# A change to a kernel

A Trainium2 kernel in raw Bass. Each change is traced through the code before it is run; then its result is given, and at the end why.

## The inputs

From the reference program:

~~~python
D_MODEL = 1024
BATCH = 1
SEQ = 512
DEPTH = 2
HGRN_HEADS = 4
HGRN_KEY = 128
HGRN_VAL = 128
HGRN_KW = HGRN_HEADS * HGRN_KEY
HGRN_VW = HGRN_HEADS * HGRN_VAL
HGRN_CHUNK = 64
POOL_WINDOWS = (2, 4, 8, 16)
POOL_GROUP = 128
POOL_WIDTH = POOL_GROUP * len(POOL_WINDOWS)
FOX_HEADS = 16
FOX_HEAD_DIM = 64
FOX_WIDTH = FOX_HEADS * FOX_HEAD_DIM
FOX_BLOCK = 128
EVEN_IN = 2 * HGRN_KW + 2 * HGRN_VW + 2 * POOL_WIDTH
EVEN_MIX = HGRN_VW + POOL_WIDTH
ODD_IN = 4 * FOX_WIDTH + FOX_HEADS
N_EVEN = (DEPTH + 1) // 2
N_ODD = DEPTH // 2
EPS = 1e-6
N_MIXERS = 3
CHUNK = 64
D_FF = 2816
LN_EPS = 1e-5
NORM_EPS = 1e-6
DN_ALPHA = (2 * DEPTH) ** 0.25
DN_BETA = (8 * DEPTH) ** -0.25
GLA_HEADS = 4
GLA_DK = D_MODEL // (2 * GLA_HEADS)
GLA_DV = D_MODEL // GLA_HEADS
GLA_KEY = GLA_HEADS * GLA_DK
GLA_VAL = GLA_HEADS * GLA_DV
GLA_RANK = 16
GLA_TAU = 16.0
GLA_SPLITS = (GLA_KEY, GLA_KEY, GLA_VAL, GLA_VAL, GLA_RANK)
RET_HEADS = 4
RET_DK = D_MODEL // RET_HEADS
ROPE_BASE = 10000.0
def setup_inputs(seed=0):
    out = dict(first_inputs(seed))
    for name, value in second_inputs(seed + 1).items():
        if name != "x":
            out[name + "_2"] = value
    return out
def setup_inputs(seed=0):
    import zlib
    import numpy as np
    out = dict(_drawn_inputs(seed))
    spreads = {}
    factors = {'hgrn_lb': 6.727,
     'hgrn_onorm_g': 6.816,
     'pool_scale': 7.462,
     'fox_qnorm_g': 8.0,
     'fox_knorm_g': 8.0,
     'gla_b_gate_2': 6.227,
     'gla_norm_g_2': 8.0,
     'ret_norm_g_2': 8.0}
    for name, (base, spread) in spreads.items():
        noise = np.random.default_rng([zlib.crc32(name.encode()), seed]).standard_normal(out[name].shape)
        drawn = base * np.exp(spread * noise) if base else spread * noise
        out[name] = __import__('jax').numpy.asarray(drawn.astype(out[name].dtype))
    for name, factor in factors.items():
        out[name] = (out[name] * factor).astype(out[name].dtype)
    return out
~~~

## The kernel

This version passes the check below. Parts that the changes do not touch are left out, as marked.

~~~python
from collections import defaultdict
from contextlib import ExitStack, contextmanager
import numpy as np
import concourse.bass as bass
from concourse import mybir
F32 = mybir.dt.float32
F32R = mybir.dt.float32r
I32 = mybir.dt.int32
ALU = mybir.AluOpType
ACT = mybir.ActivationFunctionType
AX = mybir.AxisListType.X
P = 128
T = 512
NT = T // P
D = 1024
KD = D // P
PIECE = 2048
SLOTS = 3
DFF = 2816
NH = 4
FOX_H = 16
DH = 64
EPS = 1e-6
LN_EPS = 1e-5
ALPHA = 4.0 ** 0.25
NEG = -1e30
CREDIT = 512
LEVELS = (1, 2, 4, 8, 16, 32, 64)
def _columns():
    at, out = 0, {}
    for name, n in (("ident", P), ("ones", P), ("block_ones", P), ("level", P * len(LEVELS)),
                    ("chunk_causal", P), ("causal_add", P), ("reset128", T), ("reset64", T),
                    ("pool_on", 16), ("pool_w", 4), ("pool_head", 64)):
        out[name] = (at, n)
        at += n
    return out, at
COLS, NCOLS = _columns()
def constant_tables():
    c = np.zeros((P, NCOLS), np.float32)
    def put(name, a):
        c[:, COLS[name][0]:COLS[name][0] + COLS[name][1]] = a
# ... lines 42 to 67 left out
    def __init__(self, prog, value, loop):
        self.prog, self.value, self.loop = prog, value, loop
class Progress:
    def __init__(self, k, name, eng, inc=1, credit=0):
        self.k, self.name, self.eng, self.inc = k, name, eng, inc
        self.sem = k.sem("s_" + name)
        self.n = credit
        self.seen = {}
        k.progs.append(self)
    def wait(self, *tokens):
        for t in tokens:
            if isinstance(t, str):
                self.k.wait_noted(self, t)
            elif isinstance(t, (list, tuple)):
                self.wait(*t)
            elif t is not None:
                self.k.wait_token(self, t)
class Kernel:
    def __init__(self, nc, ctx, counts):
        self.nc, self.ctx, self.counts = nc, ctx, counts
        self.loop, self.progs, self.noted, self.found = None, [], {}, {}
    def sem(self, name):
        return self.ctx.enter_context(self.nc.semaphore(name))
    def wait_token(self, me, t):
        L = self.loop
# ... lines 93 to 121 left out
    def prog(self, name):
        return next(p for p in self.progs if p.name == name)
    @contextmanager
    def rounds(self, name, n, pieces):
        L = Loop(self, name, n, pieces)
        with self.nc.Fori(0, n) as i:
            L.i = i
            self.loop = L
            yield i
            self.loop = None
        L.end()
        self.weights.end_loop(n, pieces)
class Loop:
    def __init__(self, k, name, n, pieces):
        self.k, self.name, self.n, self.pieces = k, name, n, pieces
        known = k.counts.get(name)
        self.dry = known is None
        self.pers = {} if self.dry else known["per"]
        self.last = {} if self.dry else known["last"]
        self.start = defaultdict(int, {p.name: p.n for p in k.progs})
    def per(self, prog):
        return self.pers.get(prog.name, 0)
    def end(self):
        per = {p.name: p.n - self.start[p.name] for p in self.k.progs}
        last = {a: [(t.prog.name, t.value - self.start[t.prog.name]) for t in b]
                for a, b in self.k.noted.items() if b and b[0].loop is self}
        if not self.dry:
            assert per == self.pers and last == self.last, self.name
        self.k.found[self.name] = {"per": per, "last": last}
        self.pers = per
        for p in self.k.progs:
            p.n = self.start[p.name] + self.n * per[p.name]
class Weights:
    def __init__(self, k, raw, hi, lo):
        self.k, self.raw, self.hi, self.lo = k, raw, hi, lo
        self.loaded = [k.sem(f"s_loaded{s}") for s in range(SLOTS)]
        self.rounded = [k.sem(f"s_rounded{s}") for s in range(SLOTS)]
        self.split = [k.sem(f"s_split{s}") for s in range(SLOTS)]
        for s in range(SLOTS):
            k.nc.vector.sem_inc(self.split[s], 1)
        self.n = {what: [0] * SLOTS for what in ("load", "convert", "use")}
    def number(self, what, s, k=1, plus=0):
        L, n = self.k.loop, self.n[what][s]
        if L is None:
            return n * k + plus
        return L.i * (L.pieces.count(s) * k) + (n * k + plus)
    def end_loop(self, n, pieces):
        for what in self.n:
            for s in range(SLOTS):
                self.n[what][s] += (n - 1) * pieces.count(s)
    def load(self, s, halves):
        self.n["load"][s] += 1
        sp = self.k.nc.sync
        sp.wait_ge(self.split[s], self.number("load", s))
        for dst, src in halves:
            sp.dma_start(dst, src).then_inc(self.loaded[s], 16)
    def convert(self, s, gate=None):
        self.n["convert"][s] += 1
        k, nc = self.k, self.k.nc
        if gate is None:
            nc.scalar.wait_ge(self.loaded[s], self.number("convert", s, k=32))
        else:
            nc.gpsimd.wait_ge(self.loaded[s], self.number("convert", s, k=32))
            po = k.prog("pool")
            po.wait("gate")
            raw = self.raw[:, s, :].rearrange("p (c n) -> p c n", n=D)
            ins = nc.gpsimd.tensor_tensor(raw, raw, gate.unsqueeze(1).broadcast_to((P, 2, D)), ALU.mult)
            ins.then_inc(po.sem, 1)
            po.n += 1
            k.prog("act").wait(Token(po, po.n, k.loop))
        k.prog("act").wait(f"used{s}")
        nc.scalar.activation(self.hi[:, s, :], self.raw[:, s, :], ACT.Copy).then_inc(self.rounded[s], 1)
        nc.vector.wait_ge(self.rounded[s], self.number("convert", s))
        nc.vector.tensor_tensor(self.lo[:, s, :], self.raw[:, s, :], self.hi[:, s, :].bitcast(F32),
                                ALU.subtract).then_inc(self.split[s], 1)
    def use(self, s):
        self.n["use"][s] += 1
        self.k.nc.tensor.wait_ge(self.split[s], self.number("use", s, plus=1))
def build(nc, a, counts):
    with ExitStack() as ctx:
        k = Kernel(nc, ctx, counts)
        emit(nc, ctx, k, a)
        return k.found
def emit(nc, ctx, k, a):
    def sb(name, shape, dt=F32, c=ctx):
        return c.enter_context(nc.sbuf_tensor(name, shape, dt))
    psum = ctx.enter_context(nc.psum_tensor("psum", [P, 8, T], F32))
    bank = [psum[:, b, :] for b in range(8)]
# ... lines 210 to 213 left out
    oh_hi, oh_lo = sb("oh_hi", [P, 2, T], F32R), sb("oh_lo", [P, 2, T], F32R)
# ... lines 215 to 221 left out
    stat = sb("stat", [P, NT, 24])
    def const(name, lo=0, n=None):
        at, size = COLS[name]
        return consts[:, at + lo:at + lo + (size - lo if n is None else n)]
    ident, ones = const("ident"), const("ones")
    PE = Progress(k, "pe", nc.tensor, credit=CREDIT)
    SC = Progress(k, "act", nc.scalar, credit=CREDIT)
    VE = Progress(k, "dve", nc.vector, credit=CREDIT)
    PO = Progress(k, "pool", nc.gpsimd, credit=CREDIT)
    SP = Progress(k, "sp", nc.sync)
    for e in (PE, SC, VE, PO):
        e.eng.sem_inc(e.sem, CREDIT)
    W = k.weights = Weights(k, w_raw, w_hi, w_lo)
    def do(e, ins, note=None):
        ins.then_inc(e.sem, e.inc)
        e.n += e.inc
        t = Token(e, e.n, k.loop)
        if note:
            k.noted[note] = [t]
        return t
    def note(name, *tokens):
        k.noted[name] = [t for t in tokens if t is not None]
    queues = {}
    def dma(name, out, in_, eng=None):
        if name not in queues:
            queues[name] = Progress(k, "dma_" + name, eng or nc.gpsimd, inc=16)
        q = queues[name]
        return do(q, q.eng.dma_start(out, in_))
    def act(out, in_, func, *waits, **kw):
        SC.wait(*waits)
        return do(SC, nc.scalar.activation(out, in_, func, **kw))
    def tt(out, x, y, op, *waits, e=VE):
        e.wait(*waits)
        return do(e, e.eng.tensor_tensor(out, x, y, op))
    def ts(out, x, s1, s2, op0, op1, *waits, e=VE):
        e.wait(*waits)
        if s2 is None:
            return do(e, e.eng.tensor_scalar(out, x, s1, None, op0))
        return do(e, e.eng.tensor_scalar(out, x, s1, s2, op0, op1))
    def stt(out, x, s, y, op0, op1, *waits):
        VE.wait(*waits)
        return do(VE, nc.vector.scalar_tensor_tensor(out, x, s, y, op0, op1))
    def recip(out, x, *waits):
        VE.wait(*waits)
        return do(VE, nc.vector.reciprocal(out, x))
    def enter_scratch():
        for e in (SC, VE, PO):
            e.wait("scratch")
    def wait_apart(*tokens):
        VE.wait(*tokens, "spare")
        do(VE, nc.vector.memset(spare[:], 0.0), "spare")
    mult, add, sub = ALU.mult, ALU.add, ALU.subtract
    def three(out, ws, wl, xs, xl, first, last):
        nc.tensor.matmul(out, ws, xs, start=first, stop=False)
        nc.tensor.matmul(out, ws, xl, start=False, stop=False)
        return nc.tensor.matmul(out, wl, xs, start=False, stop=last)
    def project(s, c, b, last=True):
        PE.wait(f"bank{b}", "h7")
        for kk in range(KD):
            w = slice(kk * 256 + c * P, kk * 256 + (c + 1) * P)
            ins = three(bank[b][:], w_hi[:, s, w], w_lo[:, s, w], h_hi[:, kk, :], h_lo[:, kk, :],
                        kk == 0, kk == KD - 1)
        if last:
            return do(PE, ins, f"used{s}")
        return do(PE, ins)
# ... lines 287 to 299 left out
    def project_pair(s, b0, b1):
        for _ in project_steps(s, b0, b1):
            pass
        return k.noted["project"][0]
    def project_tokens(s, banks, c0=0, n=256, last=True):
        per = T // n
        done = []
# ... lines 307 to 321 left out
        return done
    def split_oh(c, value, *waits, hi=oh_hi, lo=oh_lo, free="oh"):
        t1 = act(hi[:, c, :], value, ACT.Copy, free, *waits)
        t2 = tt(lo[:, c, :], value, hi[:, c, :].bitcast(F32), sub, t1)
        return t2
    def out_step(s, ready, scale=1.0, order=(0, 1), hi=oh_hi, lo=oh_lo, free="oh", then=None):
        outs = [(t, n) for t in range(NT) for n in range(2)]
        def part(j, c, first, last):
            t, n = outs[j]
            b = 4 + j % 4
            x, w = slice(t * P, (t + 1) * P), slice(c * D + n * T, c * D + (n + 1) * T)
            nc.tensor.matmul(bank[b][:], hi[:, c, x], w_hi[:, s, w], start=first, stop=False)
            nc.tensor.matmul(bank[b][:], lo[:, c, x], w_hi[:, s, w], start=False, stop=False)
            return nc.tensor.matmul(bank[b][:], hi[:, c, x], w_lo[:, s, w], start=False, stop=last)
        def evacuate(j, done):
            t, n = outs[j]
            b = 4 + j % 4
            dst = acc[:, t, n * T:(n + 1) * T]
            e = stt(dst, bank[b][:], scale, dst, mult, add, done, "acc")
            note(f"bank{b}", e)
            return e
# ... lines 343 to 350 left out
        for j in range(8):
# ... lines 352 to 361 left out
            if then and j % 2 == 1:
                then.tile(j // 2, last)
# ... lines 364 to 366 left out
    def wview(s, n=256):
        return w_raw[:, s, :].rearrange("p (k n) -> p k n", n=n)
    def load_columns(s, m, cols):
        v = m.rearrange("(k p) n -> p k n", p=P)
        W.load(s, [(wview(s)[:, :, c * P:(c + 1) * P], v[:, :, bass.ds(cols[c], P)]) for c in range(2)])
    def load_wide(s, m, col):
        v = m.rearrange("(k p) n -> p k n", p=P)
        W.load(s, [(wview(s)[:, c * 4:c * 4 + 4, :], v[:, c * 4:c * 4 + 4, bass.ds(col, 256)]) for c in range(2)])
    def load_rows(s, m, rows):
        W.load(s, [(w_raw[:, s, c * D:(c + 1) * D], m[bass.ds(rows[c], P), :]) for c in range(2)])
    def sigmoid_part(tmp, x, *waits):
        t = act(tmp, x, ACT.Exp, *waits, scale=-1.0)
        t = ts(tmp, tmp, 1.0, None, add, None, t)
        return recip(tmp, tmp, t)
# ... lines 381 to 413 left out
    fb = sb("fox_b", [FOX_H, 1])
# ... lines 415 to 426 left out
    def vc(name, j, n=1, g=0):
        return vcol[:, g, bass.ds(vec[name] + j, n)]
# ... lines 429 to 447 left out
    first = ctx.enter_context(ExitStack())
    gate = sb("gate", [P, D], c=first)
    AR = 3
# ... lines 451 to 453 left out
    def ada_load(i, j):
        r = j % AR
        SP.wait(f"ada{r}")
        nc.sync.dma_start(ada_raw[:, r, :].rearrange("p (k n) -> p k n", n=P),
                          a["ada_w"][1].rearrange("(k p) n -> p k n", p=P)[:, :, bass.ds(i * 768 + j * P, P)]
                          ).then_inc(ada_loaded[r], 16)
# ... lines 460 to 472 left out
    def ada_columns(i, b, ready):
        PE.wait(ready, f"bank{b}")
        for j in range(6):
            ins = nc.tensor.matmul(bank[b][:, j:j + 1], ada_sum[:, j, :], ones[:, 0:1], start=True, stop=True)
        t = do(PE, ins, "ada_sum")
        t = tt(mod[:, 1, bass.ds(i * 6, 6)], bank[b][:, 0:6], vc("ada_b", 24 + i * 6, 6), add, t)
        note(f"bank{b}", t)
        note("mod", t)
    even_w, odd_w = a["even_w_in"][0], a["odd_w_in"][0]
    diag4 = val[:, 3, :].rearrange("p (t n) -> p t n", n=P)
    class Boundary:
        def __init__(self, gain, shift, by_diag=False):
            self.gain, self.shift, self.by_diag = gain, shift, by_diag
            self.ready = [None] * NT
        def tile(self, t, ready):
            self.ready[t] = ready
# ... lines 489 to 509 left out
            def parts(j):
                d = done4 if j < 4 else done
                x, v = bank[j][:], val[:, j % 4, :]
                if j % 2 == 0:
                    hi = act(h_hi[:, j, :], x, ACT.Identity, d, scale=g[:, j:j + 1], bias=b[:, j:j + 1])
                    f = act(v, x, ACT.Identity, f"val{j % 4}", scale=g[:, j:j + 1], bias=b[:, j:j + 1])
                else:
                    f = ts(v, x, g[:, j:j + 1], b[:, j:j + 1], mult, add, d, f"val{j % 4}")
                    hi = act(h_hi[:, j, :], v, ACT.Copy, f)
                note(f"bank{j}", f)
                return hi, f
# ... lines 521 to 529 left out
        def rest(self):
            pass
    class Modulated(Boundary):
        def __init__(self, l):
            t = ts(col8[:, 0, :], mod[:, l, 8:16], 1.0, None, add, None, "mod", "col8")
            self.cols = tt(col8[:, 0, :], col8[:, 0, :], vc("norm_g", l * 8, 8), mult, t)
            SC.wait(self.cols)
            super().__init__(col8[:, 0, :], mod[:, l, 0:8], by_diag=True)
        def tile(self, t, ready):
            x = stat[:, t, 0:1]
            r = act(val[:, 0:2, :], acc[:, t, :].rearrange("p (a b) -> p a b", a=2), ACT.Square, ready,
                    "val0", "val1", accum_out=x)
            note("val0", r)
            note("val1", r)
            r = act(x, x, ACT.Ln, r, scale=1.0 / D, bias=eps[:, 0:1])
            r = act(x, x, ACT.Exp, r, scale=-0.5)
            self.ready[t] = ts(diag4[:, t, :], ident, x, None, mult, None, r, "transposed")
    def spread_gate(l):
        v = val[:, 0:2, :].rearrange("p a (j n) -> p (a j) n", n=P)
        t = tt(v, ident.unsqueeze(1).broadcast_to((P, KD, P)),
               mod[:, l, 16:24].unsqueeze(2).broadcast_to((P, KD, P)), mult, "mod", "val0", "val1", "val2", "val3")
        for c in range(2):
            PE.wait(t, f"bank{c}")
            tp = do(PE, nc.tensor.matmul(bank[c][:], ones, val[:, c, :], start=True, stop=True))
            note(f"val{c}", tp)
            t_g = act(gate[:, c * T:(c + 1) * T], bank[c][:], ACT.Copy, tp, "gate")
            note(f"bank{c}", t_g)
        note("gate", t_g)
    with ExitStack() as c2:
        NP = 3 * D // 256
        RING = 5
        first_w, first_sum = sb("ada_first", [P, RING, KD * 256], c=c2), sb("first_sum", [P, RING, 256], c=c2)
        w0 = a["ada_w"][0].rearrange("(k p) n -> p k n", p=P)
        def fetch(n):
            SP.wait(f"ada_free{n % RING}")
            note(f"arrived{n}", dma(f"ada_first{n % RING}", first_w[:, n % RING, :].rearrange("p (k n) -> p k n", n=256),
                                    w0[:, :, n * 256:(n + 1) * 256], nc.sync))
# ... lines 567 to 591 left out
        def sum_partitions(n, t, b=7):
            PE.wait(t, f"bank{b}")
            for c in range(2):
                ins = nc.tensor.matmul(bank[b][:, 2 * n + c:2 * n + c + 1],
                                       first_sum[:, n % RING, c * P:(c + 1) * P], ones[:, 0:1], start=True, stop=True)
            return do(PE, ins, f"first_sum{n % RING}")
        def add_bias(n0, n1, t, b=7):
            cols = slice(2 * n0, 2 * n1)
            t = tt(mod[:, 0, cols], bank[b][:, cols], vc("ada_b", 2 * n0, 2 * (n1 - n0)), add, t)
            note(f"bank{b}", t)
            note("mod", t)
# ... lines 603 to 611 left out
        for t in range(NT):
            start.tile(t, None)
# ... lines 614 to 624 left out
    def cross_tiles(q0, kend, edge, ex, ST, vw, b0, b1, *waits):
        t1 = ts(ex[:, 0, :], q0[:, 2 * P:3 * P], edge[:, 1:2], None, mult, None, *waits)
        t2 = ts(ex[:, 1, :], q0[:, 3 * P:4 * P], edge[:, 2:3], None, mult, None)
        t3 = ts(ex[:, 2, :], ex[:, 1, :], edge[:, 1:2], None, mult, None, t2)
# ... lines 629 to 641 left out
    def diag_scores(kk, qq, b, *waits):
        PE.wait(f"bank{b}", *waits)
        for j in range(NT):
            t = nc.tensor.matmul(bank[b][:, j * P:(j + 1) * P], kk[:, j * P:(j + 1) * P],
                                 qq[:, j * P:(j + 1) * P], start=True, stop=True)
        return do(PE, t)
    def keep_diag(ST, mask, b, t):
        diag = ST.rearrange("p (j x) -> p j x", x=640)[:, :, 0:P]
        m = mask.bitcast(I32).unsqueeze(1).broadcast_to((P, NT, P))
        wait_apart(t, "diag")
        u = do(VE, nc.vector.copy_predicated(diag, m, bank[b][:].rearrange("p (j x) -> p j x", x=P)))
        note(f"bank{b}", u)
        note("diag", u)
        return u
    def masked_diag(ST, mask, kk, qq, b, *waits):
        t = diag_scores(kk, qq, b, *waits)
        return t, keep_diag(ST, mask, b, t)
    def head_values(b, v, c, ST, *waits):
        PE.wait(f"bank{b}", *waits)
        for j in range(NT):
            ins = nc.tensor.matmul(bank[b][:, j * P:T], v[:, j, c * P:(c + 1) * P],
                                   ST[:, j * 640:j * 640 + T - j * P], start=j == 0, stop=j == NT - 1)
        return do(PE, ins)
    def tile_view(x, n=P):
        return x.rearrange("p (j n) -> p j n", n=n)
    with ExitStack() as c2:
# ... lines 668 to 678 left out
        ST = sb("e_ST", [P, NT * 640], c=c2)
# ... lines 680 to 685 left out
        def even_rows(i, s=2):
            load_rows(s, a["even_w_out"][0], (i * P, i * P + 512))
        def even_out(s=2, then=None):
            W.use(s)
            out_step(s, ("e_r1", "e_r0"), order=(1, 0), then=then)
        def even_body(i, more=True, late=False):
            if more:
                load_columns(0, even_w, (i * P, i * P + 512))
# ... lines 694 to 756 left out
            for n in range(len(LEVELS)):
                z = n % 2
                after = level_operands(n + 1) if n + 1 < len(LEVELS) else None
                u = keep_diag(ST[:], ident if n == 0 else const("level", (n - 1) * P, P), 6 + z, td)
                td = diag_scores(s_ks[:, z, :], s_qs[:, z, :], 7 - z, ready)
                note(f"e_qs{z}", td)
                ready = after
                next(steps)
            u = keep_diag(ST[:], const("level", (len(LEVELS) - 1) * P, P), 6 + len(LEVELS) % 2, td)
            tu = tgb = k.noted["project"][0]
            note("e_key", td)
            note("e_q", td)
            t_ga = act(s_ga, bank[3][:], ACT.Silu, tga, "e_ga")
            note("bank3", t_ga)
            t_gb = act(s_gb, bank[1][:], ACT.Silu, tgb, "e_qs0")
            note("bank1", t_gb)
            t = act(s_u[:, 0, 16:16 + T], bank[0][:], ACT.Copy, tu, "e_u")
            t_u = act(s_E[:, 0, :], bank[0][:], ACT.Copy, "e_E0")
            note("bank0", t_u)
            nc.scalar.preload_act_table_set("natural_log_exp_and_others")
            tp = head_values(2, s_v[:], 0, ST[:], u, t_v, t_cr)
# ... lines 778 to 781 left out
            for n in range(4):
                sh = 2 ** n
                src, dst = s_u[:, n % 2, :], s_u[:, (n + 1) % 2, :]
                t = stt(dst[:, 16:16 + T], src[:, 16 - sh:16 - sh + T],
                        const("pool_on")[:, bass.ds(i * 4 + n, 1)], src[:, 16:16 + T], mult, add, t)
            pooled = s_u[:, 0, 16:16 + T]
            t = tt(s_u[:, 0, 16:32], s_u[:, 0, 16:32], const("pool_head")[:, bass.ds(i * 16, 16)], mult, t)
            t = stt(s_qs[:, 0, :], pooled, const("pool_w")[:, bass.ds(i, 1)], s_E[:, 0, :], mult, sub, t)
            note("e_E0", t)
            note("e_u", t)
            PE.wait(t, "bank0", t_pw, t_pw)
            t = do(PE, nc.tensor.matmul(bank[0][:], s_pw, s_qs[:, 0, :], start=True, stop=True))
            note("e_pw", t)
            t = stt(s_gb, bank[0][:], vc("pool_scale", i), s_gb, mult, mult, t, t_gb)
            note("bank0", t)
            t_gb = t
            PE.wait(tsq, "bank3")
            t = do(PE, nc.tensor.matmul(bank[3][:], ones, s_sq, start=True, stop=True))
            if late:
                even_rows(i, 1)
                W.convert(1, gate[:])
                even_out()
            t = act(s_rs, bank[3][:], ACT.Ln, t, scale=1.0 / P, bias=eps[:, 0:1])
            note("bank3", t)
            t = act(s_rs, s_rs, ACT.Exp, t, scale=-0.5)
            t = stt(s_rs, bank[2][:], vc("onorm", i), s_rs, mult, mult, t)
            note("bank2", t)
            t = tt(s_ga, s_ga, s_rs, mult, t, t_ga)
            note("e_qs1", t)
            r1 = split_oh(1, s_gb, t_gb)
            note("e_qs0", r1)
            note("e_r1", r1)
            r0 = split_oh(0, s_ga, t)
            note("e_ga", r0)
            note("e_r0", r0)
            ada_columns(i, 7, t_ada)
        nc.scalar.preload_act_table_set("natural_log_exp_and_others")
        even_body(0, more=False)
        with k.rounds("even", NH - 2, [0, 1, 2, 1]) as i:
            even_body(i + 1)
        even_body(NH - 1, late=True)
        even_out(1, then=Modulated(1))
        spread_gate(1)
    note("scratch", *k.noted["h7"], *k.noted["gate"])
    ada_buf.close()
    def narrow(n, b, ctx2, name):
        hi, lo = sb(name + "_hi", [P, KD, P], F32R, ctx2), sb(name + "_lo", [P, KD, P], F32R, ctx2)
        t1 = do(VE, nc.vector.memset(hi[:].bitcast(F32), 0.0))
        t2 = do(VE, nc.vector.memset(lo[:].bitcast(F32), 0.0))
        t3 = act(hi[:, :, 0:16], narrow_raw[:, n, :, :], ACT.Copy, t_narrow, t1, t2)
        t4 = tt(lo[:, :, 0:16], narrow_raw[:, n, :, :], hi[:, :, 0:16].bitcast(F32), sub, t2, t3)
        PE.wait(t4, "h7", f"bank{b}")
        for kk in range(KD):
            ins = three(bank[b][:], hi[:, kk, :], lo[:, kk, :], h_hi[:, kk, :], h_lo[:, kk, :],
                        kk == 0, kk == KD - 1)
        return do(PE, ins)
    def log_sigmoid(out, tmp, xb, *waits):
        t = act(tmp, xb, ACT.Abs, *waits)
        t = act(tmp, tmp, ACT.Exp, t, scale=-1.0)
        t = act(tmp, tmp, ACT.Ln, t, bias=eps[0:tmp.shape[0], 2:3])
        return stt(out, xb, 0.0, tmp, ALU.min, sub, t)
    with ExitStack() as c2:
        enter_scratch()
        cum = sb("o_cum", [FOX_H, T], c=c2)
        with ExitStack() as c3:
            t = narrow(0, 0, c3, "fl")
            xb, tmp, lf = (sb(n, [FOX_H, T], c=c3) for n in ("fl_x", "fl_t", "fl_l"))
            t = act(xb[:], bank[0][0:FOX_H, :], ACT.Identity, t, bias=fb[:, 0:1])
            note("bank0", t)
            t = log_sigmoid(lf[:], tmp[:], xb[:], t)
            VE.wait(t)
            t1 = do(VE, nc.vector.memset(tmp[:], 1.0))
            VE.wait(t1, t)
            t_cum = do(VE, nc.vector.tensor_tensor_scan(cum[:], tmp[:], lf[:], 0.0, mult, add))
            note("scratch", t_cum)
        enter_scratch()
        gq8 = sb("o_gq8", [P, 1], c=c2)
        t_gq = ts(gq8[:], vc("qnorm", 0), DH ** -0.5, None, mult, None)
        o_qn, o_kn = sb("o_qn", [P, 2, T], c=c2), sb("o_kn", [P, 2, T], c=c2)
        o_v, o_g = sb("o_v", [P, NT, 256], c=c2), sb("o_g", [P, NT, 256], c=c2)
        o_S, o_PT = sb("o_S", [P, 3, 2, T], c=c2), sb("o_PT", [P, 2, T], c=c2)
        o_sq, o_rs = o_S[:, 0, :, :], o_PT
        o_row, o_bias = sb("o_row", [FOX_H, 2, T], c=c2), sb("o_bias", [P, 4, T], c=c2)
        o_m, o_l = sb("o_m", [P, 16], c=c2), sb("o_l", [P, 16], c=c2)
        def head_norm(dst, g, src, b, *waits):
            tb = []
            for c in range(2):
                t = act(o_sq[:, c, :], bank[src + c][:], ACT.Square, waits[c], "o_S0")
                PE.wait(t, f"bank{b + c}")
                tb.append(do(PE, nc.tensor.matmul(bank[b + c][:], const("block_ones"), o_sq[:, c, :],
                                                  start=True, stop=True)))
            note("o_S0", *tb)
            for c in range(2):
                t = act(o_rs[:, c, :], bank[b + c][:], ACT.Ln, tb[c], f"o_PT{c}", scale=1.0 / DH, bias=eps[:, 0:1])
                note(f"bank{b + c}", t)
                t = act(o_rs[:, c, :], o_rs[:, c, :], ACT.Exp, t, scale=-0.5)
                t = stt(dst[:, c, :], bank[src + c][:], g, o_rs[:, c, :], mult, mult, t, "o_qk")
                note(f"bank{src + c}", t)
                note(f"o_PT{c}", t)
            return t
        def odd_body(i, then=None):
            for s, col in ((0, 0), (1, 1024), (2, 2048), (0, 3072)):
                load_wide(s, odd_w, i * 256 + col)
            load_rows(1, a["odd_w_out"][0], (i * 256, i * 256 + P))
            W.convert(1)
            W.use(0)
            tq = project_pair(0, 0, 1)
            W.convert(2)
            W.use(1)
            tk = project_pair(1, 2, 3)
            for hh in range(4):
                z = hh % 2
                t = ts(o_row[:, z, :], cum[:], ident[0:FOX_H, bass.ds(i * 4 + hh, 1)], -1.0, mult, mult, f"o_row{z}")
                PE.wait(t, f"bank{4 + z}")
                t = do(PE, nc.tensor.matmul(bank[4 + z][:], ones[0:FOX_H, :], o_row[:, z, :], start=True, stop=True),
                       f"o_row{z}")
                t_bias = act(o_bias[:, hh, :], bank[4 + z][:], ACT.Copy, t, "o_bias")
                note(f"bank{4 + z}", t_bias)
            t_qn = head_norm(o_qn, gq8[:, 0:1], 0, 4, tq, tq)
            W.convert(0)
            W.use(2)
            tv = project_tokens(2, (6, 7))
            t_kn = head_norm(o_kn, vc("knorm", 0), 2, 4, tk, tk)
            for c in range(2):
                t_v = act(o_v[:, 2 * c:2 * c + 2, :].rearrange("p t n -> p (t n)"), bank[6 + c][:], ACT.Copy,
                          tv[c], "o_v")
                note(f"bank{6 + c}", t_v)
            W.convert(1, gate[:])
            W.use(0)
            tg = project_tokens(0, (0, 1))
            for c in range(2):
                t_g = act(o_g[:, 2 * c:2 * c + 2, :].rearrange("p t n -> p (t n)"), bank[c][:], ACT.Silu,
                          tg[c], "o_g")
                note(f"bank{c}", t_g)
            nc.scalar.preload_act_table_set("natural_log_exp_and_others")
            def scores(n):
# ... lines 918 to 920 left out
                for e in range(2):
                    rows = slice(e * DH, (e + 1) * DH)
                    x = nc.tensor.matmul(bank[b + e][:, 0:w], o_qn[rows, pair, t * P:w],
                                         o_kn[rows, pair, 0:w], start=True, stop=True)
                x = do(PE, x)
                S = o_S[:, z, :, 0:w]
                y = tt(S, psum[:, b:b + 2, 0:w], o_bias[:, 2 * pair:2 * pair + 2, 0:w], add, x, f"o_S{z}", t_bias)
                note(f"bank{b}", y)
                note(f"bank{b + 1}", y)
                d = o_S[:, z, :, t * P:w]
                y = tt(d, d, const("causal_add").unsqueeze(1).broadcast_to((P, 2, P)), add, y)
                VE.wait(y)
                m = o_m[:, 2 * n:2 * n + 2]
                y = do(VE, nc.vector.tensor_reduce(m, S, AX, ALU.max))
                return ts(m, m, -1.0, None, mult, None, y)
            def exps(n, y):
                w, z, m = (n // 2 + 1) * P, n % 3, o_m[:, 2 * n:2 * n + 2]
                for e in range(2):
                    y = act(o_S[:, z, e, 0:w], o_S[:, z, e, 0:w], ACT.Exp, y, bias=m[:, e:e + 1],
                            accum_out=o_l[:, 2 * n + e:2 * n + e + 1])
                return y
            def turn(n, e_done):
# ... lines 943 to 946 left out
                for e in range(2):
                    PE.wait(f"bank{e}")
                    for j in range(t + 1):
                        x = nc.tensor.transpose(bank[e][:, j * P:(j + 1) * P],
                                                o_S[:, z, e, j * P:(j + 1) * P], ident)
                    xs.append(do(PE, x))
                note(f"o_S{z}", xs[1])
                for e in range(2):
                    xs[e] = act(o_PT[:, e, 0:w], bank[e][:, 0:w], ACT.Copy, xs[e], f"o_PT{e}")
                    note(f"bank{e}", xs[e])
                return xs
# ... lines 958 to 989 left out
            note("o_bias", ahead[-1])
            note("o_qk", k.noted["o_PT1"][0])
            note("o_v", k.noted["o_PT1"][0])
            PE.wait("bank4", "bank5", ready[-1])
            for c in range(2):
                for t in range(NT):
                    x = do(PE, nc.tensor.transpose(bank[4 + c][:, t * P:(t + 1) * P],
                                                   o_g[:, t, c * P:(c + 1) * P], ident))
                r = split_oh(c, bank[4 + c][:], x)
                note(f"bank{4 + c}", r)
                if c == 0:
                    r0 = r
            note("o_g", x)
            W.convert(0)
            W.use(1)
            out_step(1, (r0, r), then=then)
        class Plain(Boundary):
            def rest(self):
                PO.wait("transposed")
                note("acc", do(PO, nc.gpsimd.tensor_tensor(
                    acc[:], acc[:], alpha[:, 0:1].unsqueeze(2).broadcast_to((P, NT, D)), mult)))
        odd_body(0)
        with k.rounds("odd", 2, [0, 1, 2, 0, 1]) as i:
            odd_body(i + 1)
        odd_body(3, then=Plain(const("ones"), zero8))
        note("scratch", *k.noted["h7"])
    first.close()
    lng, lnb = sb("lng", [P, D]), sb("lnb", [P, D])
    class LayerNorm(Boundary):
        def __init__(self, l, m, final=False):
            at = (l * 3 + m) * KD
            self.final, self.out = final, []
            PO.wait("ln_vec")
            dma("ln_vec", lng[:], a["ln_g_2"][l, m].partition_broadcast(P))
            self.vec = dma("ln_vec", lnb[:], a["ln_b_2"][l, m].partition_broadcast(P))
            super().__init__(vcol[:, 1, at:at + 8], vcol[:, 1, 48 + at:56 + at])
        def begin(self):
            if not self.final:
                act(lng[:], lng[:], ACT.Copy, self.vec, scale=ALPHA)
                self.vec = act(lnb[:], lnb[:], ACT.Copy, scale=ALPHA)
            return self
        def tile(self, t, ready):
            s = stat[:, t, :]
            VE.wait(ready)
            for n in range(2):
                r = do(VE, nc.vector.bn_stats(s[:, 6 * n:6 * n + 6], acc[:, t, n * T:(n + 1) * T]))
            VE.wait(r)
            r = do(VE, nc.vector.bn_aggr(s[:, 12:14], s[:, 0:12]))
            mean, rstd, shift = s[:, 12:13], s[:, 14:15], s[:, 15:16]
            r = act(rstd, s[:, 13:14], ACT.Ln, r, bias=eps[:, 1:2])
            r = act(rstd, rstd, ACT.Exp, r, scale=-0.5)
            if not self.final:
                r = stt(shift, mean, -1.0, rstd, mult, mult, r)
                self.ready[t] = act(acc[:, t, :], acc[:, t, :], ACT.Identity, r, scale=rstd, bias=shift)
                return
            r = stt(acc[:, t, :], acc[:, t, :], mean, lng[:], sub, mult, r, self.vec)
            r = stt(acc[:, t, :], acc[:, t, :], rstd, lnb[:], mult, add, r)
            SP.wait(r)
            self.out.append(dma("out", a["out"].rearrange("b (t p) d -> t p (b d)", p=P)[t], acc[:, t, :], nc.sync))
        def features(self):
            if self.final:
                SP.wait(self.out[-1])
            else:
                super().features()
        def rest(self):
            for t in range(NT):
                g = tt(acc[:, t, :], acc[:, t, :], lng[:], mult, "transposed", self.vec, e=PO)
                g = tt(acc[:, t, :], acc[:, t, :], lnb[:], add, g, e=PO)
            note("acc", g)
            note("ln_vec", g)
    def ffn(l, w):
        with ExitStack() as c2:
            enter_scratch()
            f_s, f_h = sb(f"f_s{l}{w}", [P, 2, T], c=c2), sb(f"f_h{l}{w}", [P, 2, T], c=c2)
            ffn_rounds(f_s, f_h, l, w)
            note("scratch", *k.noted["h7"])
    def ffn_rounds(f_s, f_h, l, w):
        w_in, w_out = a["ffn_w_in_2"][l, w], a["ffn_w_out_2"][l, w]
        def hidden(s):
            tg = tu = project_pair(s, 2 * s, 2 * s + 1)
            t = act(f_s[:, s, :], bank[2 * s][:], ACT.Silu, tg, f"f_h{s}")
            note(f"bank{2 * s}", t)
            t = tt(f_h[:, s, :], f_s[:, s, :], bank[2 * s + 1][:], mult, t, tu)
            note(f"bank{2 * s + 1}", t)
            r = split_oh(s, f_h[:, s, :], t)
            note(f"f_h{s}", r)
            return r
        def body(i, more=True, then=None):
            load_columns(0, w_in, (i * 256, i * 256 + DFF))
            load_columns(1, w_in, (i * 256 + P, i * 256 + P + DFF))
# ... lines 1080 to 1082 left out
            W.use(0)
            r0 = hidden(0)
            if more:
                W.convert(0)
            W.use(1)
            r1 = hidden(1)
            W.use(2)
            out_step(2, (r0, r1), scale=0.5, then=then)
        n = DFF // 256
        final = (l, w) == (1, 1)
        nc.scalar.preload_act_table(ACT.Silu)
        then = LayerNorm(l, 2 * w, final)
        body(0)
        with k.rounds(f"ffn{l}{w}", n - 2, [0, 1, 2]) as i:
            body(i + 1)
        body(n - 1, more=not final, then=then.begin())
    def gla():
        m = a["gla_w_in_2"][0]
        with ExitStack() as c2:
            enter_scratch()
            low = sb("g_low", [16, T], c=c2)
            with ExitStack() as c3:
                t = narrow(1, 0, c3, "gl")
                t_low = act(low[:], bank[0][0:16, :], ACT.Copy, t)
                note("bank0", t_low)
                note("scratch", t_low)
            enter_scratch()
            g_wg = sb("g_wg", [16, P], c=c2)
            g_q, g_k, g_x, g_l, g_c64, g_c128 = (sb("g_" + n, [P, T], c=c2)
                                                for n in ("q", "k", "x", "l", "c64", "c128"))
            g_v, g_r = sb("g_v", [P, NT, 256], c=c2), val[:, 1:3, :]
            g_E, g_d = sb("g_E", [P, 3, T], c=c2), sb("g_d", [P, 2, T], c=c2)
            g_qd, g_kinv, g_k64, g_q0, g_kend = (sb("g_" + n, [P, T], c=c2)
                                                for n in ("qd", "kinv", "k64", "q0", "kend"))
            g_ex, g_edge = val[:, 0, 0:3 * P].rearrange("p (a n) -> p a n", n=P), sb("g_edge", [P, NT], c=c2)
            ST = sb("g_ST", [P, NT * 640], c=c2)
            g_sq, g_rs = g_d, g_x
            t_z = do(VE, nc.vector.memset(ST[:], 0.0))
            SC.wait(t_z); VE.wait(t_z)
            nc.scalar.preload_act_table_set("natural_log_exp_and_others")
            def rows(i, s=2):
                load_rows(s, a["gla_w_out_2"][0], (i * 256, i * 256 + P))
            def body(i, more=True, late=False):
                b_o = 2 if late else 6
                load_columns(0, m, (i * P, i * P + 512))
                load_wide(1, m, i * 256 + 1024)
                if more:
                    rows(i + -1)
                load_wide(1, m, i * 256 + 2048)
                PO.wait("g_wg")
                t_wg = dma("w_gate", g_wg[:], a["gla_w_gate_2"][0][:, bass.ds(i * P, P)])
                W.convert(1)
                if more:
                    W.convert(2)
                W.use(0)
                tq = tk = project_pair(0, 0, 1)
                PE.wait(t_low, t_wg, "bank2")
                t = do(PE, nc.tensor.matmul(bank[2][:], g_wg[:], low[:], start=True, stop=True), "g_wg")
                t = act(g_x[:], bank[2][:], ACT.Identity, t, "g_x", bias=vc("b_gate", i))
                note("bank2", t)
                t = log_sigmoid(g_l[:], g_E[:, 0, :], g_x[:], t, "g_E")
                note("g_x", t)
                VE.wait(t, "g_c")
                do(VE, nc.vector.tensor_tensor_scan(g_c64[:], const("reset64"), g_l[:], 0.0, mult, add))
                t_c = do(VE, nc.vector.tensor_tensor_scan(g_c128[:], const("reset128"), g_l[:], 0.0, mult, add))
                t_q = act(g_q[:], bank[0][:], ACT.Copy, tq, "g_q", scale=P ** -0.5)
                note("bank0", t_q)
                t_k = act(g_k[:], bank[1][:], ACT.Copy, tk, "g_k")
                note("bank1", t_k)
                W.use(1)
                tv = project_tokens(1, (4, 5))
                s16 = 1.0 / 16.0
                te = act(g_E[:, 0, :], g_c64[:], ACT.Exp, t_c, scale=s16)
                t_qd = tt(g_qd[:], g_q[:], g_E[:, 0, :], mult, te, t_q, "g_diag")
                te = act(g_E[:, 1, :], g_c64[:], ACT.Exp, scale=-s16)
                t_ki = tt(g_kinv[:], g_k[:], g_E[:, 1, :], mult, te, t_k)
                te = act(g_E[:, 2, :], g_c128[:], ACT.Exp, scale=s16)
                t_q0 = tt(g_q0[:], g_q[:], g_E[:, 2, :], mult, te, "cross")
# ... lines 1161 to 1172 left out
                for c in range(2):
                    t_v = act(g_v[:, 2 * c:2 * c + 2, :].rearrange("p t n -> p (t n)"), bank[4 + c][:],
                              ACT.Copy, tv[c], "pv")
                    note(f"bank{4 + c}", t_v)
                W.convert(1)
                if more and not late:
                    W.use(2)
                    out_step(2, ("g_r0", "g_r1"))
# ... lines 1181 to 1191 left out
                tsq = []
                PE.wait(t_v, *k.noted["bank5"], *k.noted["bank4"])
                for c in range(2):
                    tp = head_values(b_o + c, g_v[:], c, ST[:], u)
                    tsq.append(act(g_sq[:, c, :], bank[b_o + c][:], ACT.Square, tp, "g_E", "g_sq"))
                note("pv", tp)
                PE.wait("bank0")
                for c in range(2):
                    PE.wait(tsq[c])
                    ins = nc.tensor.matmul(bank[0][:], ones, g_sq[:, c, :], start=c == 0, stop=c == 1)
                t = do(PE, ins, "g_sq")
                if late:
# ... lines 1204 to 1206 left out
                    out_step(2, ("g_r0", "g_r1"))
                t = act(g_rs[:], bank[0][:], ACT.Ln, t, scale=1.0 / 256, bias=eps[:, 0:1])
                note("bank0", t)
                t = act(g_rs[:], g_rs[:], ACT.Exp, t, scale=-0.5)
# ... lines 1211 to 1229 left out
    def retention():
        m = a["ret_w_in_2"][0]
        with ExitStack() as c2:
# ... lines 1233 to 1238 left out
            t3 = dma("ret_g", ng, a["ret_norm_g_2"][0].partition_broadcast(P), nc.scalar)
            VE.wait(t1, t2, t3)
            qr, kr = sb("r_q", [P, 2, T], c=c2), sb("r_k", [P, 2, T], c=c2)
            r_t = val
            r_v, r_g = sb("r_v", [P, NT, T], c=c2), sb("r_g", [P, NT, T], c=c2)
            ST = sb("r_ST", [P, NT, T], c=c2)
            o2_hi, o2_lo = sb("o2_hi", [P, 2, T], F32R, c2), sb("o2_lo", [P, 2, T], F32R, c2)
            nc.scalar.preload_act_table_set("natural_log_exp_and_others")
            def rotate(dst, b, tks, *waits):
                x1, x2 = bank[b][:], bank[b + 1][:]
                t = tt(dst[:, 0, :], x1, cos[:], mult, *tks, *waits)
                u = tt(r_t[:, 0, :], x2, sin, mult)
                t = tt(dst[:, 0, :], dst[:, 0, :], r_t[:, 0, :], sub, u)
                t = tt(dst[:, 1, :], x1, sin, mult)
                note(f"bank{b}", t)
                u = tt(r_t[:, 1, :], x2, cos[:], mult)
                note(f"bank{b + 1}", u)
                return tt(dst[:, 1, :], dst[:, 1, :], r_t[:, 1, :], add, u)
            def rows(i, s, half):
                load_rows(s, a["ret_w_out_2"][0], (i * 512 + half * 256, i * 512 + half * 256 + P))
            def turn_out():
                PE.wait("r_values")
                for c in range(4):
                    PE.wait(f"bank{4 + c}")
                    for q in range(NT):
                        x = do(PE, nc.tensor.transpose(bank[4 + c][:, q * P:(q + 1) * P],
                                                       r_g[:, q, c * P:(c + 1) * P], ident))
                    own = {} if c < 2 else {"hi": o2_hi, "lo": o2_lo, "free": "o2"}
                    r = split_oh(c % 2, bank[4 + c][:], x, **own)
                    note(f"bank{4 + c}", r)
                    note(f"r_o{c}", r)
                note("r_g", x)
            def out_half(s, half, then=None):
                W.use(s)
                if half == 0:
                    out_step(s, ("r_o0", "r_o1"))
                else:
                    out_step(s, ("r_o2", "r_o3"), hi=o2_hi, lo=o2_lo, free="o2", then=then)
            def body(i, more=True):
                load_wide(0, m, i * 256)
                load_wide(1, m, i * 256 + 1024)
# ... lines 1280 to 1370 left out
_INS = ["x", "c", "norm_g", "ada_w", "ada_b", "hgrn_lb", "even_w_in", "hgrn_onorm_g", "pool_w", "pool_scale",
# ... lines 1372 to 1374 left out
def kernel(**inputs):
# ... lines 1376 to 1382 left out
    for _ in range(2):
        nc = _bacc.Bacc("TRN2", target_bir_lowering=False, num_devices=1)
        dt = _mybir.dt.float32
        a = {n: nc.dram_tensor(f"in_{n}", v.shape, dt, kind="ExternalInput").ap() for n, v in arrays.items()}
        a["out"] = nc.dram_tensor("out", (1, T, D), dt, kind="ExternalOutput").ap()
# ... lines 1388 to 1391 left out
~~~

## The check

Each version is built for the chip and then run in the instruction-level simulator with its race detector on. The run must end, and the outputs must be finite and agree with the reference within bounds. A version can fail by a data race, a semaphore race, a deadlock, NaN or inf, wrong values, a read of memory that it has not written, or a refusal by the build. The simulator fills memory that was never written with NaN and refuses most reads of bytes that still belong to an earlier tile. The race detector takes semaphore waits and drains, with what follows from them, as order. Queue order serves between TensorE's matmuls and transposes, except in the row-tile case below; on another engine it does not order a compute instruction's write after an earlier compute instruction's read, whatever the distance. It also counts as data races, when nothing orders them, two engines on one PSUM bank and 32-partition quadrant, reads included; two matmuls from different row tiles of one tiling mode into one bank and quadrant; and two Pool instructions in which different Q7 cores both read or both write the same 16 partitions, the cores being counted from each operand's start partition. A wait on an engine's compute instruction covers its earlier compute instructions. Most reads of SBUF or PSUM bytes last written under another tensor's name are refused, padding included.

## Change 1, to the kernel above

~~~diff
--- before.py
+++ after.py
@@ -824,17 +824,18 @@
         spread_gate(1)
     note("scratch", *k.noted["h7"], *k.noted["gate"])
     ada_buf.close()
-    def narrow(n, b, ctx2, name):
-        hi, lo = sb(name + "_hi", [P, KD, P], F32R, ctx2), sb(name + "_lo", [P, KD, P], F32R, ctx2)
-        t1 = do(VE, nc.vector.memset(hi[:].bitcast(F32), 0.0))
-        t2 = do(VE, nc.vector.memset(lo[:].bitcast(F32), 0.0))
+    def narrow(n, b):
+        hi, lo = (x[:].rearrange("p c (j n) -> p (c j) n", n=P) for x in (oh_hi, oh_lo))
+        VE.wait("oh")
+        t1 = do(VE, nc.vector.memset(oh_hi[:].bitcast(F32), 0.0))
+        t2 = do(VE, nc.vector.memset(oh_lo[:].bitcast(F32), 0.0))
         t3 = act(hi[:, :, 0:16], narrow_raw[:, n, :, :], ACT.Copy, t_narrow, t1, t2)
         t4 = tt(lo[:, :, 0:16], narrow_raw[:, n, :, :], hi[:, :, 0:16].bitcast(F32), sub, t2, t3)
         PE.wait(t4, "h7", f"bank{b}")
         for kk in range(KD):
             ins = three(bank[b][:], hi[:, kk, :], lo[:, kk, :], h_hi[:, kk, :], h_lo[:, kk, :],
                         kk == 0, kk == KD - 1)
-        return do(PE, ins)
+        return do(PE, ins, "oh")
     def log_sigmoid(out, tmp, xb, *waits):
         t = act(tmp, xb, ACT.Abs, *waits)
         t = act(tmp, tmp, ACT.Exp, t, scale=-1.0)
@@ -843,18 +844,6 @@
     with ExitStack() as c2:
         enter_scratch()
         cum = sb("o_cum", [FOX_H, T], c=c2)
-        with ExitStack() as c3:
-            t = narrow(0, 0, c3, "fl")
-            xb, tmp, lf = (sb(n, [FOX_H, T], c=c3) for n in ("fl_x", "fl_t", "fl_l"))
-            t = act(xb[:], bank[0][0:FOX_H, :], ACT.Identity, t, bias=fb[:, 0:1])
-            note("bank0", t)
-            t = log_sigmoid(lf[:], tmp[:], xb[:], t)
-            VE.wait(t)
-            t1 = do(VE, nc.vector.memset(tmp[:], 1.0))
-            VE.wait(t1, t)
-            t_cum = do(VE, nc.vector.tensor_tensor_scan(cum[:], tmp[:], lf[:], 0.0, mult, add))
-            note("scratch", t_cum)
-        enter_scratch()
         gq8 = sb("o_gq8", [P, 1], c=c2)
         t_gq = ts(gq8[:], vc("qnorm", 0), DH ** -0.5, None, mult, None)
         o_qn, o_kn = sb("o_qn", [P, 2, T], c=c2), sb("o_kn", [P, 2, T], c=c2)
@@ -863,6 +852,17 @@
         o_sq, o_rs = o_S[:, 0, :, :], o_PT
         o_row, o_bias = sb("o_row", [FOX_H, 2, T], c=c2), sb("o_bias", [P, 4, T], c=c2)
         o_m, o_l = sb("o_m", [P, 16], c=c2), sb("o_l", [P, 16], c=c2)
+        def forget_gates():
+            xb, tmp, lf = o_S[0:FOX_H, 1, 0, :], o_S[0:FOX_H, 1, 1, :], o_S[0:FOX_H, 2, 0, :]
+            t = narrow(0, 7)
+            t = act(xb, bank[7][0:FOX_H, :], ACT.Identity, t, bias=fb[:, 0:1])
+            note("bank7", t)
+            t = log_sigmoid(lf, tmp, xb, t)
+            t1 = do(VE, nc.vector.memset(tmp, 1.0))
+            VE.wait(t1, t)
+            t = do(VE, nc.vector.tensor_tensor_scan(cum[:], tmp, lf, 0.0, mult, add))
+            for name in ("o_cum", "o_S1", "o_S2"):
+                note(name, t)
         def head_norm(dst, g, src, b, *waits):
             tb = []
             for c in range(2):
@@ -879,19 +879,22 @@
                 note(f"bank{src + c}", t)
                 note(f"o_PT{c}", t)
             return t
-        def odd_body(i, then=None):
+        def odd_body(i, first=False, then=None):
             for s, col in ((0, 0), (1, 1024), (2, 2048), (0, 3072)):
                 load_wide(s, odd_w, i * 256 + col)
             load_rows(1, a["odd_w_out"][0], (i * 256, i * 256 + P))
             W.convert(1)
             W.use(0)
             tq = project_pair(0, 0, 1)
+            if first:
+                forget_gates()
             W.convert(2)
             W.use(1)
             tk = project_pair(1, 2, 3)
             for hh in range(4):
                 z = hh % 2
-                t = ts(o_row[:, z, :], cum[:], ident[0:FOX_H, bass.ds(i * 4 + hh, 1)], -1.0, mult, mult, f"o_row{z}")
+                t = ts(o_row[:, z, :], cum[:], ident[0:FOX_H, bass.ds(i * 4 + hh, 1)], -1.0, mult, mult,
+                       f"o_row{z}", "o_cum")
                 PE.wait(t, f"bank{4 + z}")
                 t = do(PE, nc.tensor.matmul(bank[4 + z][:], ones[0:FOX_H, :], o_row[:, z, :], start=True, stop=True),
                        f"o_row{z}")
@@ -1008,7 +1011,7 @@
                 PO.wait("transposed")
                 note("acc", do(PO, nc.gpsimd.tensor_tensor(
                     acc[:], acc[:], alpha[:, 0:1].unsqueeze(2).broadcast_to((P, NT, D)), mult)))
-        odd_body(0)
+        odd_body(0, first=True)
         with k.rounds("odd", 2, [0, 1, 2, 0, 1]) as i:
             odd_body(i + 1)
         odd_body(3, then=Plain(const("ones"), zero8))
@@ -1101,12 +1104,6 @@
         with ExitStack() as c2:
             enter_scratch()
             low = sb("g_low", [16, T], c=c2)
-            with ExitStack() as c3:
-                t = narrow(1, 0, c3, "gl")
-                t_low = act(low[:], bank[0][0:16, :], ACT.Copy, t)
-                note("bank0", t_low)
-                note("scratch", t_low)
-            enter_scratch()
             g_wg = sb("g_wg", [16, P], c=c2)
             g_q, g_k, g_x, g_l, g_c64, g_c128 = (sb("g_" + n, [P, T], c=c2)
                                                 for n in ("q", "k", "x", "l", "c64", "c128"))
@@ -1136,7 +1133,10 @@
                     W.convert(2)
                 W.use(0)
                 tq = tk = project_pair(0, 0, 1)
-                PE.wait(t_low, t_wg, "bank2")
+                if not more:
+                    note("g_low", act(low[:], bank[3][0:16, :], ACT.Copy, narrow(1, 3)))
+                    note("bank3", *k.noted["g_low"])
+                PE.wait("g_low", t_wg, "bank2")
                 t = do(PE, nc.tensor.matmul(bank[2][:], g_wg[:], low[:], start=True, stop=True), "g_wg")
                 t = act(g_x[:], bank[2][:], ACT.Identity, t, "g_x", bias=vc("b_gate", i))
                 note("bank2", t)
~~~

### Trace

1. The hunks, in the diff's order.
 - `narrow` loses its scratch tensors. `hi`, `lo` become views `[P, 8, 128]` of `oh_hi`, `oh_lo`. `VE.wait("oh")` is added, and the final matmul token is noted as "oh".
 - The fox block loses its inner stack (`fl_hi`, `fl_lo`, `fl_x`, `fl_t`, `fl_l`), the "scratch" note on `t_cum` and the second `enter_scratch()`.
 - `forget_gates()` is added: `xb`, `tmp`, `lf` are rows 0:16 of `o_S[.,1,0]`, `o_S[.,1,1]`, `o_S[.,2,0]`. It uses bank 7 and notes "bank7", "o_cum", "o_S1", "o_S2".
 - `odd_body` gains `first=False`. With `first`, `forget_gates()` runs after `project_pair(0, 0, 1)`. The `ts` into `o_row` now also waits "o_cum".
 - The call becomes `odd_body(0, first=True)`.
 - `gla` loses its inner stack and second `enter_scratch()`.
 - In gla's `body`, `if not more` runs `narrow(1, 3)` and copies `bank[3][0:16, :]` to `low`, noting "g_low" and "bank3". The gate matmul waits "g_low".

2. Shapes in `narrow`. `oh_hi` is `[P, 2, 512]` F32R, 4096 bytes per partition. `"p c (j n) -> p (c j) n"` with n=128 gives c j = 8 = `KD` and n = 128. c steps 512 elements and j steps 128, so the merged step is a uniform 128. `hi[:, kk, :]` is 128 stationary columns and `h_hi[:, kk, :]` is 512 moving columns, so one bank is filled. The memset covers all 1024 elements, then columns 0:16 of each block are overwritten. No unwritten weight is read.

3. Are the old readers of `oh_hi`/`oh_lo` finished before the memsets? `split_oh` takes `free="oh"` as its wait before writing the same buffers, so "oh" stands for the last readers; the note inside `out_step` is in left-out lines. `VE.wait("oh")` stands ahead of both memsets. The SC write of `hi` waits t1 and t2. The VE write of `lo` waits t2 and t3. PE waits t4, which follows t3. Each write is ordered.

4. Is the next write of `oh` held back? `return do(PE, ins, "oh")` replaces the note with the last `narrow` matmul. The next `split_oh` has SC wait "oh" for `hi`. Its VE write of `lo` waits t1, which follows that SC wait. A wait on an engine's compute instruction covers its earlier compute instructions, so all 24 matmuls are covered. This closes.

5. Scratch. Before, `enter_scratch()` ran twice because `fl_*` and `o_*` shared addresses. With `fl_*` gone the remaining call waits on `*k.noted["h7"], *k.noted["gate"]` on SC, VE and PO. The first new scratch writes are `gq8` by VE, then `xb` by SC, both after that call. The old second wait guarded only the removed aliasing. In space the change only removes tensors.

6. Ordering and deadlock at `odd_body(0)`. PE issues `project_pair`, then `narrow` into bank 7 after waits on t4, "h7" and "bank7". VE reaches the memsets after `W.convert(1)`'s subtraction, which needs only slot 1's load and rounding. SC's copy needs VE's memsets. Nothing in the chain waits on a later `W.convert(2)` or `W.use(1)`, so no cycle appears. Bank 7 is next used by `project_tokens(2, (6, 7))`, whose bank waits are in left-out lines; "bank7" is noted by the evacuating act.

7. `forget_gates`, instruction by instruction.
 - SC: `xb` <- bank 7 rows 0:16, waits the PE token. The slice starts at partition 0, and ScalarE may read PSUM.
 - SC: `act(tmp, xb, ACT.Abs, *waits)` waits the previous act.
 - SC: Exp in place on `tmp`, waits Abs. SC: Ln in place on `tmp`, waits Exp, `bias=eps[0:16, 2:3]`.
 - VE: `stt(out, xb, 0.0, tmp, ALU.min, sub, t)` waits Ln, reads `xb` and `tmp`, writes `lf`.
 - VE: `t1 = do(VE, nc.vector.memset(tmp, 1.0))` writes `tmp`.
 - VE: `VE.wait(t1, t)`, then the scan reads `tmp` and `lf` and writes `cum`.

8. Is the memset of `tmp` ordered after the `stt` that reads `tmp`? The old block had `t = log_sigmoid(...)`, then `VE.wait(t)`, then the memset, then `VE.wait(t1, t)`. The new block keeps only the last wait, which stands after the memset. `do` only calls `then_inc` and counts; `log_sigmoid` returns the `stt` token without waiting on it. The last VE wait before the memset is therefore the Ln token, and that token precedes the `stt`.
 The `stt` reads `o_S[0:16, 1, 1, :]`, 2048 bytes per partition, and the memset writes exactly those bytes. Both are on VectorE. By the check, queue order on an engine other than TensorE does not order a compute instruction's write after an earlier compute instruction's read, whatever the distance. No drain stands between them. The Trainium skill, in "VectorE: DVE Perf Modes", describes the pipeline flush between ops but warns that it is not a data-visibility fence. That warning measures read-after-write; here the check's own statement about write-after-read decides. The pair is an unordered read and write.

9. Can another instruction on the queue supply the order? There is none between the two: no convert, no `wait_apart`, no act. The memset has no dependence on `lf`. The pair occurs once, in `odd_body(0)`, on every run and every schedule.

10. The remaining uses of `o_S`. `head_norm` uses `o_S[:, 0]`, untouched by the gates. `scores` waits `o_S{z}` on VE, and for z = 1, 2 that is now the scan token, which covers the earlier reads; the SC accesses lie before the `stt`'s wait. Names agree, since every access is under `o_S`. This closes.

11. `cum` in later heads. `o_row` waits "o_cum" in the loop as well. The token was noted outside any loop, as "h7" is, and "h7" is waited inside loops by `project`. The body of `wait_noted` is left out. The parameter `first` shadows the stack `first` only inside `odd_body`, so `first.close()` still refers to the stack.

12. gla. `if more: rows(i + -1)` shows that `more` is false where no previous head exists, head 0; the calls themselves are left out. `narrow(1, 3)` has PE wait "bank3". The copy to `low` waits the PE token, and "g_low" gates the matmul. `low` is written before its first read, after `enter_scratch()`. The "oh" wait in `narrow` covers the previous block's output step. No dropped wait matters here, because `narrow`'s overwrites of `oh_hi` and `oh_lo` stand behind its `VE.wait("oh")`, and the inner stack is gone.

13. Weighing. The layout of `narrow`, the scratch wait, the bank notes and the gla move all hold on the printed lines. The dropped `VE.wait(t)` leaves the memset of `tmp` unordered after the `stt` read, on every schedule. The values may well come out right, since the memset follows in the queue, but the race detector has no order for the pair. The forecast is a data race in `forget_gates` in `odd_body(0)`.

Verdict before the run: it fails with a data race (chance of passing: 4 in 100).

### Result

The version failed with a data race.

~~~text
RaceCondition: Single-core race (core 0)
WRITE(o_S) without proper synchronization with prior op READ(o_S) which is DVE instruction #366, but this WRITE is only synchronized with DVE instructions through #365.
Prior Instruction I-3195 : DVE TensorScalarPtr wait:S[s_act]>=712 out=[dt.float32@o_S_set+2048:[[3072, 16], [1, 512]]] in=[dt.float32@o_S_set+1024:[[3072, 16], [1, 512]], 0, dt.float32@o_S_set+1536:[[3072, 16], [1, 512]]] op0=AluOpType.min reverse0=False op1=AluOpType.subtract reverse1=False apply_transpose=False is_tensor_scalar_addr=False is_scalar_tensor_tensor=True is_tensor_tensor_scan=False negate_second_output=False  update:S[s_dve]++1
Current Instruction I-3196 : DVE Memset out=[dt.float32@o_S_set+1536:[[3072, 16], [1, 512]]] mode=Const constant=1065353216  update:S[s_dve]++1
~~~

## Trying a fix

Step 8 of the trace found this. Instruction I-3195, DVE #366, is the `stt` that reads `tmp` at `o_S_set+1536`; I-3196 is the memset of those bytes, synchronized only through #365. The repair is to wait for the `stt` token before that memset.

~~~diff
--- before.py
+++ after.py
@@ -859,4 +859,5 @@
             note("bank7", t)
             t = log_sigmoid(lf, tmp, xb, t)
+            VE.wait(t)
             t1 = do(VE, nc.vector.memset(tmp, 1.0))
             VE.wait(t1, t)
~~~

At the new line `t` is still the `stt` token from `log_sigmoid`, so the memset follows the read of `tmp`. The `stt` stands earlier in the same queue and needs nothing later from VectorE, so no cycle arises, and no space is added. A second fault could still show in the reused `oh_hi`, `oh_lo` or in gla's moved `narrow`, whose surroundings are partly left out; their printed waits appear to close, so a pass is likely. Chance of passing: 91 in 100.

The patched version passed the check.

The run confirms that one `VE.wait(t)` ahead of the memset cures the fault. It takes back no other line. No other printed place needs the wait. The check ran the reuse of `oh_hi` and `oh_lo` and gla's moved `narrow` only together, which the forecast left open over left-out lines; the patched version was not run on a chip.

## Why change 1 failed

The deciding rule is the check's own: on an engine other than TensorE, queue order does not order a compute instruction's write after an earlier compute instruction's read. Before the change, a `VE.wait(t)` ahead of the memset protected these lines.

The Trainium skill, under "VectorE: DVE Perf Modes", reports stale data measured on a read after a write between two VectorE ops with no semaphore between them. The pair here is a write after a read, and no chip run of it is shown, so harm on a chip is unclear.

The trace in hindsight. The forecast of a data race was right, and step 8 decided it. Step 9 holds too: no VectorE instruction stands between the pair.

Step 5 is false in "The old second wait guarded only the removed aliasing": that wait on `t_cum` also put VectorE's reads of `cum` for `o_row` after the scan that writes it. The added "o_cum" wait takes this over, so no fault follows.

Step 6 is false in "after `W.convert(1)`'s subtraction, which needs only slot 1's load and rounding": the rounding is an activation that also waits `used1`, by `k.prog("act").wait(f"used{s}")`. No cycle follows from it.

Steps 3, 6 and 11 touch left-out lines of `out_step`, `project_tokens` and `wait_noted`. Step 12 infers from `rows(i + -1)` that `more` is false at head 0, with the calls left out. The pass of the patched version, which differs by one wait, settles for the check the doubts over "oh", bank 7, "o_cum" and the gla move.

To carry over. When a block is moved into a helper and its scratch views are renamed, compare its waits one by one, and for each write that reuses a temporary check that a wait or a drain, or what follows from them, orders the earlier reads before it; on an engine other than TensorE, queue order alone does not order a compute instruction's write after an earlier compute instruction's read.
